# A change to a kernel

A Trainium2 kernel in raw Bass. Each change is traced through the code before it is run; then its result is given, and at the end why.

## The inputs

From the reference program:

~~~python
D_MODEL = 1024
BATCH = 1
SEQ = 256
DEPTH = 2
N_MEM = 256
HEAD_DIM = 64
MIX_WIDTH = 3 * D_MODEL // 4
MIX_HEADS = MIX_WIDTH // HEAD_DIM
MEM_HEADS = 4
MEM_WIDTH = MEM_HEADS * HEAD_DIM
NSA_KV_GROUPS = 4
NSA_GROUP_SIZE = MIX_HEADS // NSA_KV_GROUPS
KV_WIDTH = NSA_KV_GROUPS * HEAD_DIM
CMP_BLOCK = 32
CMP_STRIDE = 16
CMP_HIDDEN = 2 * HEAD_DIM
SEL_BLOCK = 64
SEL_TOPN = 16
WINDOW = 512
NSA_Q_BLOCK = 64
FORCE_SCORE = 1.0e4
NSA_IN = MIX_WIDTH + 6 * KV_WIDTH + 3 * MIX_HEADS + MEM_WIDTH
DECAY_LORA = 64
ICLR_LORA = 64
GATE_LORA = 160
RW_SHIFT = 3 * MIX_WIDTH + DECAY_LORA + ICLR_LORA + GATE_LORA
RW_IN = RW_SHIFT + MEM_WIDTH
GN_EPS = 64e-5
FFN_HIDDEN = -(-8 * D_MODEL // (3 * 256)) * 256
N_NSA = (DEPTH + 1) // 2
N_RWKV = DEPTH // 2
RMS_EPS = 1e-6
NEG_INF = -1e30
DEPTH_2 = 1
CHUNK = 128
N_SGU_GROUPS = 8
SGU_WIDTH = D_MODEL
SGU_GROUP_DIM = SGU_WIDTH // N_SGU_GROUPS
N_HEADS = 8
HEAD_DIM_2 = 128
ATTN_WIDTH = N_HEADS * HEAD_DIM_2
Q_BLOCK = 128
def setup_inputs(seed=0):
    out = dict(first_inputs(seed))
    for name, value in second_inputs(seed + 1).items():
        if name != "x":
            out[name + "_2"] = value
    return out
def setup_inputs(seed=0):
    import zlib
    import numpy as np
    out = dict(_drawn_inputs(seed))
    spreads = {}
    factors = {'norm_mem': 7.099,
     'rw_w2': 50.981,
     'rw_k_k': 24.576,
     'rw_lnx_b': 14.573,
     'nsa_gate_b': 3.416,
     'rw_a2': 3.084,
     'rw_k_a': 6.412,
     'rw_lnx_w': 7.101}
    for name, (base, spread) in spreads.items():
        noise = np.random.default_rng([zlib.crc32(name.encode()), seed]).standard_normal(out[name].shape)
        drawn = base * np.exp(spread * noise) if base else spread * noise
        out[name] = __import__('jax').numpy.asarray(drawn.astype(out[name].dtype))
    for name, factor in factors.items():
        out[name] = (out[name] * factor).astype(out[name].dtype)
    return out
~~~

## The kernel

This version passes the check below. Parts that the changes do not touch are left out, as marked.

~~~python
import math
from contextlib import ExitStack
import numpy as np
import concourse.bass as bass
from concourse import mybir
F32 = mybir.dt.float32
F32R = mybir.dt.float32r
ALU = mybir.AluOpType
ACT = mybir.ActivationFunctionType
AX = mybir.AxisListType
P = 128
D = 1024
S = 256
QT = S // P
KT = D // P
DH = 64
H = 12
# ... lines 18 to 25 left out
NT = H * DH // P
EPS = 1e-6
GN_EPS = 64e-5
# ... lines 29 to 33 left out
SPLITS = 2
PIECES = 2
SLOT = 2048
# ... lines 37 to 49 left out
def shape_constants():
    i = np.arange(P)[:, None]
    t = np.arange(P)[None, :]
    parts = {}
    parts["ident"] = (i == t)
    same = (i // CH) == (t // CH)
    parts["wkv_mask"] = np.concatenate([same & (i < t), same & (i <= t)], 1)
# ... lines 57 to 62 stand in the diff
    for qt in range(QT):
        k = np.arange((qt + 1) * P)[None, :]
        d = (qt * P + i) - k
        dist.append(np.where(d >= 0, -d, NEG))
        causal.append(np.where(d >= 0, 0.0, NEG))
# ... lines 68 to 72 left out
    for qt in range(QT):
        d = qt * P + i - end
        dist[:, qt] = np.where(d >= 0, -d, NEG)
        mask[:, qt] = (d >= 0) & (np.arange(16)[None, :] < NCMP)
    parts["cmp_dist"] = dist.reshape(P, -1)
    parts["cmp_mask"] = mask.reshape(P, -1)
    slopes = np.array([[[SLOPES[head_of(p, j)] for j in range(NT)]] * QT for p in range(2)])
# ... lines 80 to 85 stand in the diff
        cols += a.shape[1]
    return at, np.ascontiguousarray(np.concatenate([np.asarray(a, np.float32) for a in parts.values()], 1))
VEC = {}
for _n, _k in (("norm1", 16), ("norm_mem", 16), ("norm2", 16), ("mix_pre_g_2", 8), ("ffn_pre_g_2", 8),
# ... lines 90 to 98 left out
def build(nc, T, out, ctx):
# ... lines 100 to 102 left out
    def sem(name):
        if name not in sems:
            sems[name] = ctx.enter_context(nc.semaphore(name))
        return sems[name]
    CAT, cst_np = shape_constants()
    base = (nc.sbuf_base + 63) // 64 * 64
    fixed_at = [0]
    def place(name, n, at=None, dtype=F32):
        if at is None:
            column = fixed_at[0]
            fixed_at[0] += (n + 7) // 8 * 8
        else:
            column = SHARED + at
        assert base + 4 * (column + n) <= nc.sbuf_usable_end
        return nc.alloc_sbuf_tensor_at(name, [P, n], dtype, offset=base + 4 * column)[:, :]
    ring = place("ring", RING * SLOT)
    x_res = place("x_res", QT * D)
# ... lines 120 to 126 stand in the diff
    vmem1 = place("vmem1", QT * 256)
    qmem = place("qmem", 2 * S)
    sbuf_s = place("sbuf_s", 2 * 512)
    sbuf_p = place("sbuf_p", 2 * 512)
    sbuf_pt = place("sbuf_pt", 2 * 512)
    zshift = place("zshift", 2 * 2 * (S + 1))
# ... lines 133 to 139 stand in the diff
    w_lo = place("w_lo", SPLITS * SLOT, W_LO, F32R)
    FREE = 2 * SPLITS * SLOT
    hT_hi = place("hT_hi", FT * S, FREE, F32R)
    hT_lo = place("hT_lo", FT * S, FREE + FT * S, F32R)
# ... lines 144 to 148 left out
    fm = (tiles(act_hi), tiles(act_lo))
    hT = (tiles(hT_hi), tiles(hT_lo))
    def C(name, rows=P):
        o, n = CAT[name]
        return cst[0:rows, o:o + n]
    ident = C("ident")
    def V(name, i, j=0):
        o, _ = VEC[name]
        return vec[:, o + i:o + i + 1]
    arena_at = [0]
    def take(n):
        a = arena[:, arena_at[0]:arena_at[0] + n]
        arena_at[0] += n
        assert arena_at[0] <= ARENA
        return a
# ... lines 164 to 169 left out
    arena_at[0] = HT_END
# ... lines 171 to 173 left out
    arena_at[0] = FREE
# ... lines 175 to 192 left out
    arena_at[0] = MEM = (arena_at[0] + 7) // 8 * 8
# ... lines 194 to 204 left out
    mem_fm = [tuple(tiles(place(f"mem{l}_{part}", KT * S, MEM + (2 * l + m) * KT * S, F32R))
                    for m, part in enumerate(("hi", "lo"))) for l in range(2)]
    arena_at[0] = 0
# ... lines 208 to 216 stand in the diff
    lora = take(3 * S).rearrange("p (i t) -> p i t", i=3)
    iclr = take(NT * S).rearrange("p (i t) -> p i t", i=NT)
    sg = take(NT * S).rearrange("p (i t) -> p i t", i=NT)
    csum = take(NT * S).rearrange("p (i t) -> p i t", i=NT)
    e_in = take(NT * S).rearrange("p (i t) -> p i t", i=NT)
    kk = take(NT * S).rearrange("p (i t) -> p i t", i=NT)
    e_neg = rows_tm[:, 0:NT * S].rearrange("p (i t) -> p i t", i=NT)
    arena_at[0] = AFTER
    sc = take(H * 512).rearrange("p (u b t) -> p u b t", u=H, b=4)
    tt = take(H * P).rearrange("p (u t) -> p u t", u=H)
    tmat = take(2 * 512).rearrange("p (b u t) -> p b u t", b=2, u=4)
    emat = take(2 * 512).rearrange("p (b u t) -> p b u t", b=2, u=4)
    cmat = take(2 * 512).rearrange("p (b u t) -> p b u t", b=2, u=4)
    cmat3 = take(512)
    kbv_tm = take(3 * H * DH).rearrange("p (w c) -> p w c", w=3)
    p_end = tiny(NT * 4).rearrange("p (i c) -> p i c", i=NT)
    y_fm = rows_tm[:, 0:NT * S].rearrange("p (i t) -> p i t", i=NT)
    y0 = sbuf_s[:, 0:H * DH]
    u_tm = sbuf_p[:, 0:H * DH]
    state = sbuf_pt[:, 0:2 * NT * DH].rearrange("p (b i v) -> p b i v", b=2, i=NT)
    cross = zdelta.rearrange("p (q c) -> p q c", q=QT)
# ... lines 238 to 244 stand in the diff
    ems = [emat[:, 0], emat[:, 1], zshift[:, 512:1024].rearrange("p (u t) -> p u t", u=4)]
    cms = [cmat[:, 0], cmat[:, 1], cmat3.rearrange("p (u t) -> p u t", u=4)]
    VEC_DMAS, SMALL_DMAS = len(VEC) + 1, 4
    arena_at[0] = L2_START
# ... lines 249 to 254 left out
    arena_at[0] = FREE
# ... lines 256 to 265 left out
    narrow = zdelta[:, 0:S]
# ... lines 267 to 272 left out
    def unit(name, banks=1, slot=None, upper=False):
        number[name] = len(number)
        uses[name] = []
        for _ in range(banks):
            b = 4 + turn_of[1] % 4 if upper else turn_of[0] % 4
            turn_of[upper] += 1
            uses[name].append((b, fills[b]))
            fills[b] += 1
        if slot:
            slots.append((name, slot))
# ... lines 283 to 333 left out
    for j in range(4):
        unit(f"wo0_{j}", 4 if j == 0 else 0, slot_rows(T["w_o"][0], j))
    ffn_units("f0", T["w_ffn_in"][0], 0, T["w_ffn_in"][0], FFN, T["w_ffn_out"][0])
    rw = T["rw_w_in"][0]
    for j in range(10):
# ... lines 339 to 347 stand in the diff
            for h in range(2):
                unit(f"tr{pr}_{w}_{h}", 1, upper=True)
        for u in range(H):
            unit(f"sc{pr}_{u}", 1, upper=True)
# ... lines 352 to 360 left out
        for c in (2 * pr, 2 * pr + 1):
            if c:
                unit(f"z{c}c", 2, upper=True)
            unit(f"u{c}c", 2)
            if c < 3:
                unit(f"h{c}c", 1, upper=True)
# ... lines 367 to 375 stand in the diff
    ffn_units("f1", T["w_ffn_in"][1], 0, T["w_ffn_in"][1], FFN, T["w_ffn_out"][1])
    w2in = T["w_in_2"][0]
    unit("wsT0"), unit("wsT1")
# ... lines 379 to 407 left out
    split_no = {name: m for m, name in enumerate(split_names)}
# ... lines 409 to 418 left out
    unit_done = sem("unit_done")
    slot_landed = [sem(f"slot_landed{r}") for r in range(RING)]
    bank_free = [sem(f"bank_free{b}") for b in range(8)]
    def bank_of(name, i=0):
        return bank[uses[name][i][0]]
    def filled(name):
        return unit_done, number[name] + 1
    def evacuated(name, i=0):
        b, before = uses[name][i]
        return bank_free[b], before + 1
    def counter(name):
        return {"step": name, "counts": {}, "last": None}
    def tick(own, name=None):
        name = name or own["step"]
        own["counts"][name] = own["counts"].get(name, 0) + 1
        own["last"] = (sem(name), own["counts"][name])
        return sem(name)
    def freed(own, name, i=0):
        b, before = uses[name][i]
        own["last"] = (bank_free[b], before + 1)
        return bank_free[b]
    def last(own):
        return own["last"]
# ... lines 442 to 449 left out
    for n, (kind, _) in enumerate(heads):
# ... lines 451 to 477 left out
    cst_d = T["shape_constants"]
    vec_loads = []
    for name, (row, k) in VEC.items():
        src = T[name]
# ... lines 482 to 491 left out
    def _(sp):
        sp.dma_start(x_tm, T["x"][0].rearrange("(q p) c -> p q c", p=P)).then_inc(sem("x_in"), 16)
        sp.wait_ge(sem("vec_zero"), 1)
        for dst, src in vec_loads[1::2]:
            sp.dma_start(dst, src).then_inc(sem("vec_in"), 16)
        for n, (name, loads) in enumerate(slots):
            if n >= RING:
# ... lines 499 to 505 stand in the diff
            if name == "f1_in4":
                sp.wait_ge(unit_done, number["f1_in0"] + 1)
                for gn, g in GAIN.items():
                    src = T[gn].rearrange("(a c) -> a c", a=1) if gn == "final_norm" else T[gn]
                    sp.dma_start(gains[:, g, :], src.to_broadcast((P, D))).then_inc(sem("gains_in"), 16)
                sp.dma_start(ws_raw, T["w_spatial_2"][0].rearrange("g t s -> t g s")).then_inc(sem("ws_in"), 16)
# ... lines 512 to 514 left out
            if name == "q0":
                for v in range(2):
                    sp.dma_start(cmp_w1[:, v], T["nsa_cmp_w1"][0, v].rearrange("(a b) d e -> (b d) a e", b=2)).then_inc(sem("cmp_in"), 16)
            if name == "q2":
                sp.wait_ge(sem("fm_full"), 4)
                sp.dma_start(tm, T["mem"][0].rearrange("(q p) c -> p q c", p=P)).then_inc(sem("mem_in"), 16)
        sp.wait_ge(sem("y_done"), 1)
        sp.dma_start(out[0].rearrange("(q p) c -> p q c", p=P), tm).then_inc(sem("y_out"), 16)
        sp.wait_ge(sem("y_out"), 16)
    @block.gpsimd
    def _(pool):
        own = counter("pool_step")
# ... lines 527 to 532 stand in the diff
                for gi in range(3):
                    if pr or s > 2:
                        prev = (pr, MERGES[MERGES.index(s) - 1]) if s > 2 else (0, 32)
                        pool.wait_ge(*filled(f"e{prev[0]}_{prev[1]}_{gi}"))
                    pool.tensor_tensor(
                        cms[gi], sc[:, gi * 4:(gi + 1) * 4, 0, :],
                        C(f"merge{s}").unsqueeze(1).to_broadcast((P, 4, P)), ALU.mult).then_inc(tick(own, "merge_part"), 1)
    @block.tensor
    def _(pe):
        def begin(name):
            for b, before in uses.get(name, ()):
                if before:
                    pe.wait_ge(bank_free[b], before)
# ... lines 546 to 548 left out
        def piece(name, i):
            pe.wait_ge(sem("lo_ready"), PIECES * split_no[name] + i + 1)
# ... lines 551 to 554 left out
        def fm_unit(name, act):
# ... lines 556 to 566 left out
            ins.then_inc(unit_done, 1)
        def tm_unit(name, act):
# ... lines 569 to 580 left out
            ins.then_inc(unit_done, 1)
        def turn_narrow(name, n):
# ... lines 583 to 587 left out
            ins.then_inc(unit_done, 1)
        def row_unit(tag, j, n, act):
# ... lines 590 to 611 left out
            ins.then_inc(unit_done, 1)
# ... lines 613 to 668 left out
        def attention(which, between=None):
# ... lines 670 to 821 left out
                pe.wait_ge(sem("cst_in"), 16)
# ... lines 823 to 830 left out
        def hidden_layer(v):
# ... lines 832 to 840 left out
            ins.then_inc(unit_done, 1)
# ... lines 842 to 856 left out
        ins.then_inc(unit_done, 1)
# ... lines 858 to 863 left out
        ins.then_inc(unit_done, 1)
# ... lines 865 to 868 left out
        for p in range(2):
# ... lines 870 to 876 left out
            ins.then_inc(unit_done, 1)
# ... lines 878 to 881 left out
        for j in range(8):
# ... lines 883 to 887 left out
            ins.then_inc(unit_done, 1)
        pe.wait_ge(*evacuated("vcb"))
        for j in range(4):
# ... lines 891 to 899 left out
            ins.then_inc(unit_done, 1)
# ... lines 901 to 917 left out
        to_fm("tm_ready", 4)
        fm_ready()
        for j in range(10):
# ... lines 921 to 927 stand in the diff
                begin(f"{n}_{j}")
                for a in range(2):
                    i = 2 * j + a
                    ins = pe.matmul(bank_of(f"{n}_{j}")[:, a * S:(a + 1) * S], rw_wa2[r, i * P:(i + 1) * P],
                                    lora[r, 0, :], start=True, stop=True)
                ins.then_inc(unit_done, 1)
        for j in range(3):
            begin(f"g2_{j}")
            for a in range(2):
                i = 2 * j + a
                o = bank_of(f"g2_{j}")[:, a * S:(a + 1) * S]
# ... lines 939 to 951 stand in the diff
        pe.wait_ge(sem("o_read"), 32)
        for a in range(2):
            for qt in range(QT):
                ins = pe.transpose(bank_of("crT")[:, a * S + qt * P:a * S + (qt + 1) * P],
# ... lines 956 to 975 stand in the diff
        ffn("f1")
        for j in range(2):
            begin(f"wsT{j}")
# ... lines 979 to 981 left out
            ins.then_inc(unit_done, 1)
# ... lines 983 to 1000 left out
        pe.matmul(o[0:NFH, P:S], logf[:, 1, :], C("tri"), start=False, stop=True).then_inc(unit_done, 1)
# ... lines 1002 to 1004 left out
        for j in range(4):
# ... lines 1006 to 1011 left out
            ins.then_inc(unit_done, 1)
# ... lines 1013 to 1028 left out
    def _(act):
        own = counter("act_step")
        tiles2 = lambda a: a.rearrange("p i t -> p (i t)")
        copy = ACT.Identity
        o, n = CAT["ident"]
        act.dma_start(cst[:, o:o + n], cst_d[:, o:o + n]).then_inc(sem("ident_in"), 16)
        act.wait_ge(sem("vec_zero"), 1)
        for dst, src in vec_loads[0::2]:
            act.dma_start(dst, src).then_inc(sem("vec_in"), 16)
        def squares(r, src):
            if last(own):
                act.wait_ge(*last(own))
            act.activation(sbuf_p, src[:, 0, :], ACT.Square, accum_out=ssq[:, r, 0:1]).then_inc(tick(own, "sq_act"), 1)
        def root(r):
            act.wait_ge(sem("ms_ready"), r + 1)
            act.activation(rms[:, r, :], ssq[:, r, :], ACT.Sqrt).then_inc(tick(own, "rt_ready"), 1)
# ... lines 1045 to 1047 left out
        for p in range(2):
            act.dma_start(pos_rows[0:2 * CMP_BLOCK, p * DH:(p + 1) * DH],
                          T["nsa_cmp_pos"][0].rearrange("v l d -> (v l) d")).then_inc(sem("pos_in"), 16)
        act.dma_start(pos_rows[64:72, :], T["b_spatial_2"][0]).then_inc(sem("pos_in"), 16)
        smalls = [
            (cmp_w2[:, 0:DH], T["nsa_cmp_w2"][0, 0]), (cmp_w2[:, DH:2 * DH], T["nsa_cmp_w2"][0, 1]),
            (gate_b, T["nsa_gate_b"].to_broadcast((P, 3 * H))),
            (b_forget, T["b_forget_2"].to_broadcast((P, NFH)))]
# ... lines 1056 to 1062 stand in the diff
            fm_event[0] += 1
            for j in range(4):
                act.wait_ge(sem("fm_full"), 4 * e + j + 1)
                for k in (2 * j, 2 * j + 1):
# ... lines 1067 to 1074 left out
        def ahead(name):
            split_to(split_end(name))
        def split_to(end):
            while split_at[0] < end:
                m = split_at[0]
                split_at[0] += 1
                new = split_names[m]
                r, v = landed[new]
                act.wait_ge(slot_landed[r], v)
                if m >= SPLITS:
                    act.wait_ge(*filled(split_names[m - SPLITS]))
                for lo, hi in pieces(new):
                    act.activation(w_hi[:, (m % SPLITS) * SLOT + lo:(m % SPLITS) * SLOT + hi],
                                   ring[:, r * SLOT + lo:r * SLOT + hi], copy).then_inc(tick(own, "hi_ready"), 1)
        def evac(name, dst, func=copy, scale=1.0, src=None):
            act.wait_ge(*filled(name))
            act.activation(dst, bank_of(name)[:, :] if src is None else src, func, scale=scale).then_inc(freed(own, name), 1)
# ... lines 1092 to 1106 left out
        def copy_pt(n):
# ... lines 1108 to 1111 left out
            act.activation(sbuf_pt[:, (n % 2) * 512:(n % 2) * 512 + w], pt_bank[:, 0:w], copy).then_inc(tick(own, "pt_copied"), 1)
        def attention(which, between=None):
# ... lines 1114 to 1121 left out
        def high_hidden(tag, j):
            act.wait_ge(*evacuated(f"{tag}_in{j}"))
            act.activation(hT[0][:, j, :], hidden[:, j % 2, :], copy).then_inc(tick(own, "hidden_hi"), 1)
# ... lines 1125 to 1132 left out
        def ffn(tag, base):
            for j in range(FT):
                ahead(f"{tag}_in{j}")
                act.wait_ge(*filled(f"{tag}_in{j}"))
# ... lines 1137 to 1146 left out
        def queries(j):
            ahead(f"q{j}")
            act.wait_ge(*filled(f"q{j}"))
# ... lines 1150 to 1153 left out
            ins.then_inc(freed(own, f"q{j}"), 1)
        ahead("kc"), ahead("vc")
        act.wait_ge(sem("cst_in"), 16)
# ... lines 1157 to 1162 left out
        for v in range(2):
            if v:
                ahead("vs")
            act.wait_ge(*filled(f"hid{v}"))
            act.activation(hid[:, v, :], bank_of(f"hid{v}")[:, 0:4 * NCMP],
                           ACT.Gelu_apprx_tanh).then_inc(freed(own, f"hid{v}"), 1)
# ... lines 1169 to 1217 left out
        act.activation(lora[0:32, 2, :], lora[0:32, 2, :], ACT.Sigmoid).then_inc(tick(own, "lora_ready"), 1)
        for n, dst, b0 in (("w2", sg, "rw_w0"), ("a2", iclr, "rw_a0")):
            for j in range(3):
                act.wait_ge(*filled(f"{n}_{j}"))
# ... lines 1222 to 1229 stand in the diff
        act.activation(flat(e_neg), flat(csum), ACT.Exp, scale=C0).then_inc(tick(own, "exps_ready"), 1)
        act.wait_ge(sem("cexc_ready"), 1)
        act.activation(flat(sg), flat(sg), ACT.Exp, scale=-C0).then_inc(tick(own, "exps_ready"), 1)
        attention("mem1")
        act.wait_ge(*filled("crT"))
        act.activation(fm[0][:, 6:8, :], two("crT"), copy).then_inc(tick(own, "cross_hi"), 1)
        for pr in range(2):
# ... lines 1237 to 1243 left out
            for q in range(2):
                c = 2 * pr + q
                rq = slice(q * CH, (q + 1) * CH)
                act.wait_ge(*filled(f"u{c}c"))
                for p in range(2):
                    act.activation(u_tm[rq, p * 384:(p + 1) * 384], bank_of(f"u{c}c", p)[rq, 0:384], copy).then_inc(freed(own, f"u{c}c", p), 1)
                if c:
                    act.wait_ge(*filled(f"oi{c}c"))
                    act.wait_ge(sem("yzero_ready"), 1)
                    for p in range(2):
                        r = slice(p * DH, (p + 1) * DH)
# ... lines 1255 to 1266 stand in the diff
        root(4)
        ahead("wo1_3")
        from_banks([(fm, lambda k: ("norm2", 8 + k))])
# ... lines 1270 to 1278 left out
        part = lambda dst, j: dst[:, :, j * 256:(j + 1) * 256]
        for name, dst in (("sv", v_n), ("su", u_g)):
            for j in range(4):
                linear((f"{name}{j}",), {f"{name}{j}": (part(dst, j), ACT.Gelu_apprx_tanh, 1.0, two(f"{name}{j}"))})
                if name == "su" and j == 0:
                    act.wait_ge(sem("lnvar_ready"), 1)
                    act.activation(mv[:, 4:6], mv[:, 4:6], ACT.Sqrt).then_inc(tick(own, "lnstd_ready"), 1)
# ... lines 1286 to 1318 left out
    def _(dve):
        own = counter("dve_step")
        flat = lambda a: a.rearrange("p i t -> p (i t)")
        def mean_square(r, src):
            dve.tensor_tensor_reduce(out=sbuf_s[:, :], in0=src[:, 1, :], in1=src[:, 1, :], scale=1.0, scalar=0.0,
                                              op0=ALU.mult, op1=ALU.add, accum_out=ssq[:, r, 1:2]).then_inc(tick(own), 1)
            dve.wait_ge(*last(own))
            dve.wait_ge(sem("sq_act"), r + 1)
            dve.tensor_scalar(ssq[:, r, :], ssq[:, r, :], 1.0 / D, EPS, ALU.mult, ALU.add).then_inc(tick(own, "ms_ready"), 1)
        def inverse(r):
            dve.wait_ge(sem("rt_ready"), r + 1)
            dve.reciprocal(rms[:, r, :], rms[:, r, :]).then_inc(tick(own), 1)
# ... lines 1331 to 1363 left out
        def ahead(name):
            split_to(split_end(name))
        def split_to(end):
            while split_at[0] < end:
                m = split_at[0]
                split_at[0] += 1
                new = split_names[m]
                r, _ = landed[new]
                for i, (lo, hi) in enumerate(pieces(new)):
                    dve.wait_ge(sem("hi_ready"), PIECES * m + i + 1)
                    c = slice((m % SPLITS) * SLOT + lo, (m % SPLITS) * SLOT + hi)
                    dve.tensor_tensor(w_lo[:, c], ring[:, r * SLOT + lo:r * SLOT + hi], w_hi[:, c].bitcast(F32),
                                      ALU.subtract).then_inc(tick(own, "lo_ready"), 1)
# ... lines 1377 to 1384 left out
        def evac(name, dst, src=None):
            dve.wait_ge(*filled(name))
            dve.tensor_copy(dst, bank_of(name)[:, :] if src is None else src).then_inc(freed(own, name), 1)
# ... lines 1388 to 1438 left out
        def attention(which, between=None):
# ... lines 1440 to 1518 left out
        dve.tensor_tensor(sv[:, :, 0:NCMP], sv[:, :, 0:NCMP],
                          C("slopes").unsqueeze(2).to_broadcast((P, 24, NCMP)), ALU.mult).then_inc(tick(own, "scmp_ready"), 1)
        dve.wait_ge(*filled("glT"))
        dve.wait_ge(sem("small_in"), 16 * SMALL_DMAS)
        dve.tensor_tensor(gates, two("glT")[:, :, 0:3 * H], gate_b.unsqueeze(1).to_broadcast((P, QT, 3 * H)),
                          ALU.add).then_inc(freed(own, "glT"), 1)
        dve.wait_ge(sem("ecmp_ready"), 1)
        dve.tensor_reduce(c_cmp, sv[:, :, 0:NCMP], AX.X, ALU.add).then_inc(tick(own), 1)
# ... lines 1527 to 1534 left out
        dve.reciprocal(c_cmp, c_cmp).then_inc(tick(own), 1)
# ... lines 1536 to 1543 left out
        for j in range(4):
            p, qt = divmod(j, 2)
            dve.wait_ge(*filled(f"oc{j}"))
# ... lines 1547 to 1552 left out
            ins.then_inc(freed(own, f"oc{j}"), 1)
# ... lines 1554 to 1575 left out
        for j in range(11):
# ... lines 1577 to 1581 left out
            dve.tensor_tensor(zd[rows, 0:n, :], z[rows, 0:n, 0:S], z[rows, 0:n, 1:S + 1], ALU.subtract).then_inc(tick(own), 1)
# ... lines 1583 to 1590 left out
        dve.wait_ge(*filled("qm1"))
        for i in range(NT):
            dve.tensor_scalar(kk[:, i, :], kraw[:, i, :], V("rw_k_k", i), None, ALU.mult).then_inc(tick(own), 1)
        dve.wait_ge(*last(own))
        dve.tensor_tensor(kk_sq, kk, kk, ALU.mult).then_inc(tick(own, "sumsrc_ready"), 1)
        for j in range(3):
            dve.wait_ge(*evacuated(f"w2_{j}"))
            for i in (2 * j, 2 * j + 1):
                ins = dve.tensor_tensor_scan(csum[:, i, :], C("chunk_keep"), sg[:, i, :], 0.0, ALU.mult, ALU.add)
# ... lines 1600 to 1613 stand in the diff
        dve.wait_ge(*last(own))
        dve.scalar_tensor_tensor(out=flat(kraw), in0=flat(csum), scalar=1.0, in1=flat(kraw),
                                          op0=ALU.add, op1=ALU.mult).then_inc(tick(own), 1)
        dve.wait_ge(*last(own))
# ... lines 1618 to 1620 left out
        ins.then_inc(tick(own, "sumsrc_ready"), 1)
# ... lines 1622 to 1631 left out
        dve.memset(y_fm[:, :, 0:CH], 0.0).then_inc(tick(own, "yzero_ready"), 1)
        for j in range(3):
            dve.wait_ge(*filled(f"bs_{j}"))
            t = slice(2 * j, 2 * j + 2)
            dve.tensor_tensor(bonus[:, t, :], two(f"bs_{j}"), v_fm[:, t, :], ALU.mult).then_inc(freed(own, f"bs_{j}"), 1)
        attention("mem1")
        dve.wait_ge(sem("cross_hi"), 1)
        dve.tensor_tensor(fm[1][:, 6:8, :], two("crT"), fm[0][:, 6:8, :].bitcast(F32),
                          ALU.subtract).then_inc(freed(own, "crT"), 1)
        wmask = C("wkv_mask").unsqueeze(1).to_broadcast((P, 2, S))
        for pr in range(2):
# ... lines 1643 to 1645 left out
            for u in range(H):
                dve.wait_ge(*filled(f"sc{pr}_{u}"))
                dve.tensor_tensor(sc[:, u].rearrange("p (c b) t -> p c (b t)", c=2), two(f"sc{pr}_{u}"),
                                           wmask, ALU.mult).then_inc(freed(own, f"sc{pr}_{u}"), 1)
            dve.wait_ge(*last(own))
            for gi in range(3):
                us = slice(4 * gi, 4 * gi + 4)
                dve.tensor_tensor(tt[:, us, :], sc[:, us, 0, :],
                                           C("merge1").unsqueeze(1).to_broadcast((P, 4, P)), ALU.mult).then_inc(tick(own), 1)
                dve.wait_ge(*last(own))
                dve.tensor_tensor(tt[:, us, :], tt[:, us, :],
                                             ident.unsqueeze(1).to_broadcast((P, 4, P)), ALU.add).then_inc(tick(own, "tt_init"), 1)
            for p in range(2):
                evac(f"y0{pr}_{p}", y0[:, p * 384:(p + 1) * 384], src=bank_of(f"y0{pr}_{p}")[:, 0:384])
            for s in MERGES:
                for gi in range(3):
                    name = f"t{pr}_{s}_{gi}"
                    dve.wait_ge(*filled(name))
                    us = slice(4 * gi, 4 * gi + 4)
                    v4 = lambda b: b[:, :].rearrange("p (u t) -> p u t", u=4)
                    dve.tensor_tensor(tt[:, us, :], v4(bank_of(name, 0)), tt[:, us, :], ALU.add).then_inc(freed(own, name, 0), 1)
                    if s < 32:
                        dve.tensor_tensor(tms[gi], v4(bank_of(name, 1)), tms[gi], ALU.add).then_inc(freed(own, name, 1), 1)
                dve.wait_ge(*last(own))
            for q in range(2):
                c = 2 * pr + q
                rq = slice(q * CH, (q + 1) * CH)
                if c:
                    dve.wait_ge(*filled(f"z{c}c"))
                    for p in range(2):
                        y = y0[rq, p * 384:(p + 1) * 384]
                        dve.tensor_tensor(y, bank_of(f"z{c}c", p)[rq, 0:384], y, ALU.add).then_inc(freed(own, f"z{c}c", p), 1)
                if c < 3:
                    dve.wait_ge(*filled(f"h{c}c"))
# ... lines 1680 to 1682 left out
                    if c:
                        dve.tensor_tensor(new, h, state[:, c % 2], ALU.add).then_inc(freed(own, f"h{c}c"), 1)
                        dve.wait_ge(*last(own))
                        dve.tensor_tensor(new, new, decay, ALU.mult).then_inc(tick(own, "state_ready"), 1)
                    else:
                        dve.tensor_tensor(new, h, decay, ALU.mult).then_inc(freed(own, f"h{c}c"), 1)
            dve.wait_ge(*filled(f"oo{pr}"))
# ... lines 1690 to 1693 left out
            for a in range(2):
                y = y_fm[:, 3 * a:3 * a + 3, tok]
                dve.tensor_tensor(y, bank_of(f"oo{pr}", a)[:, 0:384].rearrange("p (i t) -> p i t", i=3), y,
                                           ALU.add).then_inc(freed(own, f"oo{pr}", a), 1)
        dve.wait_ge(*last(own))
        for j in range(3):
            dve.wait_ge(*filled(f"gm_{j}"))
# ... lines 1701 to 1728 stand in the diff
        ahead("wo1_3")
        from_banks([(fm, lambda k: ("norm2", 8 + k))])
        ffn("f1", FT)
        residual("f1_out0", f"f1_out{FT // 2 - 1}")
# ... lines 1733 to 1735 left out
        for j in range(2):
            dve.wait_ge(*filled(f"wsT{j}"))
            dve.tensor_tensor(wsT[:, 4 * j:4 * j + 4, :],
                                       bank_of(f"wsT{j}")[:, :].rearrange("p (g t) -> p g t", g=4),
                                       C("tri").unsqueeze(1).to_broadcast((P, 4, P)), ALU.mult).then_inc(freed(own, f"wsT{j}"), 1)
# ... lines 1741 to 1756 left out
        dve.tensor_scalar(mv[:, 4:6], mvv[:, :, 1], EPS, None, ALU.add).then_inc(tick(own, "lnvar_ready"), 1)
        dve.wait_ge(sem("lnstd_ready"), 1)
        dve.reciprocal(mv[:, 4:6], mv[:, 4:6]).then_inc(tick(own), 1)
        dve.wait_ge(*last(own))
        for qt in range(QT):
            dve.tensor_scalar(v_n[:, qt, :], v_n[:, qt, :], mvv[:, qt, 0:1], mv[:, 4 + qt:5 + qt],
                                       ALU.subtract, ALU.mult).then_inc(tick(own), 1)
# ... lines 1764 to 1770 left out
        dve.wait_ge(*filled("sfT"))
        dve.tensor_tensor(tmpf[:, 0], two("sfT")[:, :, 0:NFH],
                                   b_forget.unsqueeze(1).to_broadcast((P, QT, NFH)), ALU.add).then_inc(freed(own, "sfT"), 1)
# ... lines 1774 to 1780 left out
        dve.tensor_tensor(logf, tmpf[:, 0], tmpf[:, 1], ALU.subtract).then_inc(tick(own, "logf_ready"), 1)
# ... lines 1782 to 1788 left out
        dve.wait_ge(*filled("cc"))
        dve.tensor_scalar(ccum[0:NFH, :], bank_of("cc")[0:NFH, 0:S], -1.0, None, ALU.mult).then_inc(freed(own, "cc"), 1)
        for j in range(4):
            dve.wait_ge(*evacuated(f"su{j}"))
        for j in range(4):
            dve.wait_ge(*filled(f"sgu{j}"))
# ... lines 1795 to 1800 left out
            ins.then_inc(freed(own, f"sgu{j}"), 1)
# ... lines 1802 to 1834 left out
def kernel(**inputs):
# ... lines 1836 to 1847 left out
    tensors["shape_constants"] = nc.dram_tensor("shape_constants", constants.shape, F32, kind="ExternalInput").ap()
# ... lines 1849 to 1852 left out
~~~

## The check

Each version is built for the chip and then run in the instruction-level simulator with its race detector on. The run must end, and the outputs must be finite and agree with the reference within bounds. A version can fail by a data race, a semaphore race, a deadlock, NaN or inf, wrong values, a read of memory that it has not written, or a refusal by the build. The simulator fills memory that was never written with NaN and refuses most reads of bytes that still belong to an earlier tile.

## Change 1, to the kernel above

~~~diff
--- before.py
+++ after.py
@@ -57,6 +57,8 @@
     for s in (1, 2, 4, 8, 16, 32):
         parts[f"merge{s}"] = (i // (2 * s) == t // (2 * s)) & (i % (2 * s) < s) & (t % (2 * s) >= s)
     parts["head_ones"] = (i // DH) == (t // DH)
+    heads_of = 2 * np.arange(NT)[None, :, None] + i[:, :, None] // DH
+    parts["head_sel"] = (heads_of == np.arange(H)[None, None, :]).reshape(P, -1)
     parts["tri"] = i <= t
     parts["ones"] = np.ones((P, P))
     dist, causal = [], []
@@ -80,6 +82,7 @@
     parts["slopes"] = np.broadcast_to(slopes.reshape(1, -1), (P, 2 * QT * NT))
     parts["q_scale"] = np.concatenate([np.repeat(DH ** -0.5 / slopes[p, 0:1], DH, 0) for p in range(2)], 0)
     parts["dup"] = np.concatenate([i == p * DH + t % DH for p in range(2)], 1)
+    parts["head_back"] = (2 * np.arange(NT)[None, :, None] + t[:, None, :] // DH == i[:, :, None]).reshape(P, -1)
     at, cols = {}, 0
     for name, a in parts.items():
         at[name] = (cols, a.shape[1])
@@ -120,7 +123,8 @@
     act_hi = place("act_hi", KT * S, dtype=F32R)
     act_lo = place("act_lo", KT * S, dtype=F32R)
     rows_tm = place("rows_tm", QT * D)
-    cst = place("cst", cst_np.shape[1])
+    CONSTANTS = CAT["head_back"][0]
+    cst = place("cst", CONSTANTS)
     vec = place("vec", P)
     cmp_w2 = place("cmp_w2", 2 * DH)
     kmem1 = place("kmem1", 2 * S)
@@ -133,7 +137,7 @@
     zdelta = place("zdelta", 2 * S)
     small = place("small", 512)
     SHARED = fixed_at[0]
-    ARENA = 28728
+    ARENA = 28672
     arena = place("arena", ARENA, 0)
     W_HI, W_LO = 0, SPLITS * SLOT
     w_hi = place("w_hi", SPLITS * SLOT, W_HI, F32R)
@@ -208,9 +212,10 @@
     ar = take(NT * 2 * 2 * P).rearrange("p (i c b t) -> p i c b t", i=NT, c=2, b=2)
     b_fm = take(NT * S).rearrange("p (i t) -> p i t", i=NT)
     k_fm = take(NT * S).rearrange("p (i t) -> p i t", i=NT)
+    v_fm = take(NT * S).rearrange("p (i t) -> p i t", i=NT)
+    arena_at[0] = max(arena_at[0], FREE)
     g_fm = take(NT * S).rearrange("p (i t) -> p i t", i=NT)
     bonus = take(NT * S).rearrange("p (i t) -> p i t", i=NT)
-    v_fm = take(NT * S).rearrange("p (i t) -> p i t", i=NT)
     AFTER = arena_at[0]
     r_fm = take(NT * S).rearrange("p (i t) -> p i t", i=NT)
     kraw = take(NT * S).rearrange("p (i t) -> p i t", i=NT)
@@ -238,7 +243,9 @@
     zt = arena[:, AFTER:AFTER + NT * S].rearrange("p (i t) -> p i t", i=NT)
     kk_sq = b_fm
     mix_fm = zt
-    arena_at[0] = ARENA - 3 * H * DH
+    assert arena_at[0] <= ARENA - 4 * H * DH
+    arena_at[0] = ARENA - 4 * H * DH
+    head_back = take(H * DH)
     rw_wa2 = take(H * DH)
     rw_g2 = take(2 * H * DH)
     tms = [tmat[:, 0], tmat[:, 1], zshift[:, 0:512].rearrange("p (u t) -> p u t", u=4)]
@@ -339,9 +346,9 @@
         unit(f"z{j}", 1, slot_cols(rw, j * 256, (j + 1) * 256))
     unit("z10", 1, slot_cols(rw, 2560, 2560 + P))
     unit("qm1", 1, slot_cols(rw, 2592, 2848))
-    for n in ("w2", "a2", "g2", "kn", "bs"):
-        for j in range(3):
-            unit(f"{n}_{j}")
+    for n in ("w2", "a2", "g2", "kn", "kb", "bs"):
+        for j in range(3 if n != "kn" else 1):
+            unit(f"{n}_{j}" if n != "kn" else n)
     unit("crT")
     for pr in range(2):
         for w in range(3):
@@ -367,9 +374,9 @@
             if c:
                 unit(f"oi{c}c", 2, upper=True)
         unit(f"oo{pr}", 2)
-    for n in ("gm", "gv"):
-        for j in range(3):
-            unit(f"{n}_{j}")
+    for n in ("gm", "gv", "gr"):
+        for j in range(3 if n != "gv" else 1):
+            unit(f"{n}_{j}" if n != "gv" else n)
     align()
     for j in range(4):
         unit(f"wo1_{j}", 4 if j == 0 else 0, slot_rows(T["w_o"][1], j))
@@ -499,7 +506,7 @@
                 sp.wait_ge(sem("lo_ready"), PIECES * (n - RING + 1))
             if name == "f0_in4":
                 sp.wait_ge(*filled("f0_in0"))
-                for dst, src in ((rw_wa2[0:DH, :], T["rw_w2"][0]), (rw_wa2[DH:P, :], T["rw_a2"][0]),
+                for dst, src in ((head_back[0:H, :], cst_d[0:H, CONSTANTS:]), (rw_wa2[0:DH, :], T["rw_w2"][0]), (rw_wa2[DH:P, :], T["rw_a2"][0]),
                                  (rw_g2[:, 0:MW], T["rw_g2"][0, 0:P]),
                                  (rw_g2[0:32, MW:2 * MW], T["rw_g2"][0, P:P + 32])):
                     sp.dma_start(dst, src).then_inc(sem("lora_in"), 16)
@@ -527,6 +534,10 @@
         pool.memset(vec_rows, 0.0).then_inc(tick(own, "vec_zero"), 1)
         pool.wait_ge(sem("csum_ready"), 1)
         pool.tensor_tensor(sg, csum, sg, ALU.subtract).then_inc(tick(own, "cexc_ready"), 1)
+        pool.wait_ge(*evacuated("bs_2"))
+        for i in range(NT):
+            ins = pool.tensor_scalar(bonus[:, i, :], bonus[:, i, :], V("rw_lnx_b", i), None, ALU.add)
+        ins.then_inc(tick(own, "bonus_ready"), 1)
         for pr in range(2):
             pool.wait_ge(*evacuated(f"sc{pr}_{H - 1}"))
             for s in MERGES:
@@ -921,7 +932,7 @@
             fm_unit(f"z{j}", fm)
         fm_unit("z10", fm)
         fm_unit("qm1", fm)
-        pe.wait_ge(sem("lora_in"), 64)
+        pe.wait_ge(sem("lora_in"), 80)
         pe.wait_ge(sem("lora_ready"), 3)
         for n, r in (("w2", slice(0, DH)), ("a2", slice(DH, P))):
             for j in range(3):
@@ -939,13 +950,29 @@
                 pe.matmul(o, rw_g2[:, i * P:(i + 1) * P], lora[:, 1, :], start=True, stop=False)
                 ins = pe.matmul(o, rw_g2[0:32, MW + i * P:MW + (i + 1) * P], lora[0:32, 2, :], start=False, stop=True)
             ins.then_inc(unit_done, 1)
-        for n, src in (("kn", kk_sq), ("bs", bonus)):
-            pe.wait_ge(sem("sumsrc_ready"), 1 if n == "kn" else 2)
+        def head_sums(name, src, ready, step):
+            begin(name)
+            for i in range(NT):
+                pe.wait_ge(sem(ready), 1 + step * (i // 2))
+                ins = pe.matmul(bank_of(name)[0:H, 0:S], C("head_sel")[:, i * H:(i + 1) * H], src[:, i, :],
+                                start=(i == 0), stop=(i == NT - 1))
+            ins.then_inc(unit_done, 1)
+        def head_spread(tag):
             for j in range(3):
-                begin(f"{n}_{j}")
-                ins = pe.matmul(bank_of(f"{n}_{j}")[:, :], C("head_ones"),
-                                src[:, 2 * j:2 * j + 2, :].rearrange("p a t -> p (a t)"), start=True, stop=True)
+                begin(f"{tag}_{j}")
+                for a in range(2):
+                    i = 2 * j + a
+                    ins = pe.matmul(bank_of(f"{tag}_{j}")[:, a * S:(a + 1) * S],
+                                    head_back[0:H, i * P:(i + 1) * P], narrow[0:H, :], start=True, stop=True)
                 ins.then_inc(unit_done, 1)
+        head_sums("kn", kk_sq, "sumsrc_ready", 0)
+        pe.wait_ge(sem("knorm_ready"), 1)
+        head_spread("kb")
+        pe.wait_ge(sem("sumsrc_ready"), 2)
+        for j in range(3):
+            begin(f"bs_{j}")
+            pe.matmul(bank_of(f"bs_{j}")[:, :], C("head_ones"),
+                      bonus[:, 2 * j:2 * j + 2, :].rearrange("p a t -> p (a t)"), start=True, stop=True).then_inc(unit_done, 1)
         pe.wait_ge(*evacuated("qm1"))
         attention("mem1")
         begin("crT")
@@ -956,20 +983,19 @@
                                    cross[:, qt, a * P:(a + 1) * P], ident)
         ins.then_inc(unit_done, 1)
         wkv()
-        for n in ("gm", "gv"):
-            if n == "gm":
-                for a in range(2):
-                    pe.wait_ge(*evacuated("oo1", a))
-            else:
-                pe.wait_ge(sem("squares_ready"), 1)
-            for j in range(3):
-                src = y_fm if n == "gm" else zt
-                begin(f"{n}_{j}")
-                pe.matmul(bank_of(f"{n}_{j}")[:, :], C("head_ones"),
-                              src[:, 2 * j:2 * j + 2, :].rearrange("p a t -> p (a t)"), start=True, stop=True).then_inc(unit_done, 1)
+        for a in range(2):
+            pe.wait_ge(*evacuated("oo1", a))
+        for j in range(3):
+            begin(f"gm_{j}")
+            pe.matmul(bank_of(f"gm_{j}")[:, :], C("head_ones"),
+                      y_fm[:, 2 * j:2 * j + 2, :].rearrange("p a t -> p (a t)"), start=True, stop=True).then_inc(unit_done, 1)
+        head_sums("gv", zt, "squares_ready", 1)
+        pe.wait_ge(sem("rstd_ready"), 1)
+        head_spread("gr")
         pe.wait_ge(*evacuated("crT"))
-        pe.wait_ge(sem("mix1_lo"), 1)
         for j in range(4):
+            if j < 3:
+                pe.wait_ge(sem("mix1_lo"), j + 1)
             row_unit("wo1_", j, 4, fm)
         to_fm("tm_ready", 5)
         fm_ready()
@@ -1056,7 +1082,7 @@
         for dst, src in smalls:
             act.dma_start(dst, src).then_inc(sem("small_in"), 16)
         assert o == 0
-        act.dma_start(cst[:, n:], cst_d[:, n:]).then_inc(sem("cst_in"), 16)
+        act.dma_start(cst[:, n:], cst_d[:, n:CONSTANTS]).then_inc(sem("cst_in"), 16)
         fm_event = [0]
         def from_banks(outs):
             e = fm_event[0]
@@ -1222,8 +1248,7 @@
                 act.activation(dst[:, 2 * j, :], bank_of(f"{n}_{j}")[:, 0:S], ACT.Sigmoid, bias=V(b0, 2 * j))
                 act.activation(dst[:, 2 * j + 1, :], bank_of(f"{n}_{j}")[:, S:2 * S], ACT.Sigmoid,
                                         bias=V(b0, 2 * j + 1)).then_inc(freed(own, f"{n}_{j}"), 1)
-        for j in range(3):
-            evac(f"kn_{j}", k_fm[:, 2 * j:2 * j + 2, :].rearrange("p a t -> p (a t)"), ACT.Sqrt)
+        evac("kn", narrow[0:H, :], ACT.Sqrt, src=bank_of("kn")[0:H, 0:S])
         act.wait_ge(sem("csum_ready"), 1)
         flat = lambda a: a.rearrange("p i t -> p (i t)")
         act.activation(flat(e_in), flat(csum), ACT.Exp, scale=-C0).then_inc(tick(own, "exps_ready"), 1)
@@ -1255,12 +1280,18 @@
                         act.activation(
                             y_fm[r, :, c * CH:(c + 1) * CH],
                             bank_of(f"oi{c}c", p)[r, 0:384].rearrange("p (i t) -> p i t", i=NT), copy).then_inc(freed(own, f"oi{c}c", p), 1)
+        act.wait_ge(*filled("oo1"))
+        split_to(split_no["wo1_0"] + 1)
         for j in range(3):
-            act.wait_ge(*evacuated(f"gv_{j}"))
-        act.activation(flat(zt), flat(zt), ACT.Sqrt).then_inc(tick(own, "gstd_ready"), 1)
-        act.wait_ge(sem("mix1_ready"), 1)
-        ahead("qm1")
-        act.activation(fm[0][:, 0:NT, :], mix_fm, copy).then_inc(tick(own, "mix1_hi"), 1)
+            act.wait_ge(*evacuated(f"gm_{j}"))
+            act.activation(flat(zt[:, 2 * j:2 * j + 2, :]), flat(y_fm[:, 2 * j:2 * j + 2, :]),
+                           ACT.Square).then_inc(tick(own, "squares_ready"), 1)
+        split_to(split_no["wo1_1"] + 1)
+        act.wait_ge(*evacuated("gv"))
+        act.activation(narrow[0:H, :], narrow[0:H, :], ACT.Sqrt).then_inc(tick(own, "gstd_ready"), 1)
+        for j in range(3):
+            act.wait_ge(sem("mix1_ready"), j + 1)
+            act.activation(fm[0][:, 2 * j:2 * j + 2, :], mix_fm[:, 2 * j:2 * j + 2, :], copy).then_inc(tick(own, "mix1_hi"), 1)
         rows_ahead("wo1")
         act.wait_ge(*evacuated("wo1_0", 1))
         squares(4, x_tm)
@@ -1600,14 +1631,15 @@
         ins.then_inc(tick(own, "csum_ready"), 1)
         for j in range(3):
             evac(f"g2_{j}", g_fm[:, 2 * j:2 * j + 2, :].rearrange("p a t -> p (a t)"))
+        dve.wait_ge(*evacuated("kn"))
+        dve.tensor_scalar(narrow[0:H, :], narrow[0:H, :], 1e-12, None, ALU.max).then_inc(tick(own), 1)
+        dve.wait_ge(*last(own))
+        dve.reciprocal(narrow[0:H, :], narrow[0:H, :]).then_inc(tick(own, "knorm_ready"), 1)
         for j in range(3):
-            dve.wait_ge(*evacuated(f"kn_{j}"))
-        dve.tensor_scalar(flat(k_fm), flat(k_fm), 1e-12, None, ALU.max).then_inc(tick(own), 1)
-        dve.wait_ge(*last(own))
-        dve.reciprocal(flat(k_fm), flat(k_fm)).then_inc(tick(own), 1)
-        dve.wait_ge(*last(own))
-        dve.scalar_tensor_tensor(out=flat(kk), in0=flat(kk), scalar=-1.0, in1=flat(k_fm),
-                                          op0=ALU.mult, op1=ALU.mult).then_inc(tick(own), 1)
+            dve.wait_ge(*filled(f"kb_{j}"))
+            part = flat(kk[:, 2 * j:2 * j + 2, :])
+            dve.scalar_tensor_tensor(out=part, in0=part, scalar=-1.0, in1=bank_of(f"kb_{j}")[:, :],
+                                     op0=ALU.mult, op1=ALU.mult).then_inc(freed(own, f"kb_{j}"), 1)
         dve.wait_ge(sem("exps_ready"), 3)
         for i in range(NT):
             dve.tensor_scalar(csum[:, i, :], iclr[:, i, :], 1.0, V("rw_k_a", i), ALU.subtract, ALU.mult).then_inc(tick(own), 1)
@@ -1701,28 +1733,30 @@
             t = slice(2 * j, 2 * j + 2)
             dve.scalar_tensor_tensor(out=flat(y_fm[:, t, :]), in0=bank_of(f"gm_{j}")[:, :],
                                               scalar=-1.0 / DH, in1=flat(y_fm[:, t, :]), op0=ALU.mult, op1=ALU.add).then_inc(freed(own, f"gm_{j}"), 1)
-        dve.wait_ge(*last(own))
-        dve.tensor_tensor(zt, y_fm, y_fm, ALU.mult).then_inc(tick(own, "squares_ready"), 1)
+        split_to(split_no["wo1_0"] + 1)
+        dve.wait_ge(*filled("gv"))
+        dve.tensor_scalar(narrow[0:H, :], bank_of("gv")[0:H, 0:S], 1.0 / DH, GN_EPS,
+                          ALU.mult, ALU.add).then_inc(freed(own, "gv"), 1)
+        dve.wait_ge(sem("gstd_ready"), 1)
+        dve.reciprocal(narrow[0:H, :], narrow[0:H, :]).then_inc(tick(own, "rstd_ready"), 1)
+        dve.wait_ge(sem("bonus_ready"), 1)
         for j in range(3):
-            dve.wait_ge(*filled(f"gv_{j}"))
-            dve.tensor_scalar(flat(zt[:, 2 * j:2 * j + 2, :]), bank_of(f"gv_{j}")[:, :], 1.0 / DH, GN_EPS,
-                                       ALU.mult, ALU.add).then_inc(freed(own, f"gv_{j}"), 1)
-        dve.wait_ge(sem("gstd_ready"), 1)
-        dve.reciprocal(flat(zt), flat(zt)).then_inc(tick(own), 1)
-        dve.wait_ge(*last(own))
-        dve.tensor_tensor(y_fm, y_fm, zt, ALU.mult).then_inc(tick(own), 1)
-        dve.wait_ge(*last(own))
-        for i in range(NT):
-            dve.tensor_scalar(y_fm[:, i, :], y_fm[:, i, :], V("rw_lnx_w", i), V("rw_lnx_b", i),
-                                       ALU.mult, ALU.add).then_inc(tick(own), 1)
-        dve.wait_ge(*last(own))
-        dve.tensor_tensor(y_fm, y_fm, bonus, ALU.add).then_inc(tick(own), 1)
-        dve.wait_ge(*last(own))
-        dve.tensor_tensor(mix_fm, y_fm, g_fm, ALU.mult).then_inc(tick(own, "mix1_ready"), 1)
-        ahead("qm1")
-        dve.wait_ge(sem("mix1_hi"), 1)
-        dve.tensor_tensor(fm[1][:, 0:NT, :], mix_fm, fm[0][:, 0:NT, :].bitcast(F32),
-                          ALU.subtract).then_inc(tick(own, "mix1_lo"), 1)
+            dve.wait_ge(*filled(f"gr_{j}"))
+            for i in (2 * j, 2 * j + 1):
+                ins = dve.scalar_tensor_tensor(out=y_fm[:, i, :], in0=bank_of(f"gr_{j}")[:, (i % 2) * S:(i % 2 + 1) * S],
+                                               scalar=V("rw_lnx_w", i), in1=y_fm[:, i, :], op0=ALU.mult, op1=ALU.mult)
+            ins.then_inc(freed(own, f"gr_{j}"), 1)
+            dve.wait_ge(*last(own))
+            ts = slice(2 * j, 2 * j + 2)
+            dve.tensor_tensor(y_fm[:, ts, :], y_fm[:, ts, :], bonus[:, ts, :], ALU.add).then_inc(tick(own), 1)
+            dve.wait_ge(*last(own))
+            dve.tensor_tensor(mix_fm[:, ts, :], y_fm[:, ts, :], g_fm[:, ts, :], ALU.mult).then_inc(tick(own, "mix1_ready"), 1)
+        for j in range(3):
+            dve.wait_ge(sem("mix1_hi"), j + 1)
+            ts = slice(2 * j, 2 * j + 2)
+            dve.tensor_tensor(fm[1][:, ts, :], mix_fm[:, ts, :], fm[0][:, ts, :].bitcast(F32),
+                              ALU.subtract).then_inc(tick(own, "mix1_lo"), 1)
+        split_to(split_no["wo1_1"] + 1)
         rows_ahead("wo1")
         residual("wo1_0", "wo1_3")
         rms_norm(4, x_tm, tm)
~~~

### Trace

1. Hunks in order.
- Constants: `head_sel` (72 columns) and `head_back` (768 columns, last) are added.
- `cst` stops at `CONSTANTS`; `ARENA` goes from 28728 to 28672.
- `v_fm` moves below `FREE`; `g_fm` and `bonus` move to `FREE` or above. `head_back` joins the arena tail.
- Units: `kn` shrinks to 1, `kb` gets 3, `gv` shrinks to 1, `gr` gets 3.
- SP: a fifth `lora_in` DMA. Pool: `bonus` gains `rw_lnx_b`.
- PE: `lora_in` 80, `head_sums`, `head_spread`, `mix1_lo` per piece.
- ACT: `kn` to `narrow`, squares, early weight splits, per-piece `mix1_hi`.
- DVE: `knorm_ready`, kk from PSUM, `rstd_ready`, per-piece mix.

2. Do the selector shapes hold? `heads_of` is (1,6,1)+(128,1,1), giving (128,6,1). Compared with 12 heads it is (128,6,12), so 72 columns. Slice i, `[:, i*H:(i+1)*H]`, is [128,12] and marks heads 2i and 2i+1. `head_back` is (1,6,128) against (128,1,1), so 768 columns; row h is 1 where 2i+t//64 equals h. Both directions are the right mapping.

3. Is `head_back` loaded? The DMA takes `cst_d[0:H, CONSTANTS:]`, [12,768], because the part is last. The destination `head_back[0:H, :]` is also [12,768]. SP now issues 5 DMAs, 80 counts, and PE waits for 80 before either spread. The ACT load is `cst_d[:, n:CONSTANTS]`, matching `cst[:, n:]`, and `head_sel` lies inside it.

4. Arena sums. `ar` 0..3072, `b_fm` to 4608, `k_fm` to 6144, `v_fm` to 7680, then FREE = 2*2*2048 = 8192. `g_fm` ends at 9728, `bonus` at 11264 = AFTER. The first layout adds 7*1536+768 = 11520, ending at 22784. The second adds 6144+1536+3*1024+512+2304 = 13568, ending at 24832. The assert asks for at most 28672-3072 = 25600 and holds. The tail takes 768+768+1536 = 3072, exactly to 28672.

5. Total SBUF. `cst` grows by 72 columns and the arena shrinks by 56, so 16 columns or 64 bytes net, up to rounding. RING and several constant parts are left out, so the exact total cannot be formed. Any other users of the 56 removed columns would also be in left-out lines.

6. Can the lower tail start, 25600, hit a live FFN buffer? hT ends at 8192+2*5632 = 19456, which leaves 6144 columns before it. The buffers after HT_END are in left-out lines. The load still waits `filled("f0_in0")`, which follows the NSA layer's output.

7. Kn path. PE accumulates six matmuls with start only at i=0 into partitions 0..11, columns 0..255. ACT evacuates with Sqrt into `narrow[0:H]`; DVE waits `evacuated("kn")`, clamps, waits its own step, takes the reciprocal and ticks `knorm_ready`. PE waits for that and spreads. Each spread bank gets two start=True matmuls on disjoint 256-column halves. The Trainium skill's PSUM page says `first_mm` clears bits and not data, so the first half survives. DVE waits `filled(kb_j)`, with one PSUM input and one SBUF input, which is legal.

8. The removed waits around kk: does anything read kk stale? The csum `tensor_scalar` steps follow, then `wait_ge(*last(own))`, which covers the earlier DVE steps. `kk_sq` is `b_fm`; its PE read is finished once `kn` is filled, and DVE has waited for its evacuation. `k_fm` no longer holds the norm, and kk now takes it from `kb`, so no printed read still wants it.

9. `narrow` aliases `cross` in `zdelta`. Does attention overwrite it while PE spreads? DVE waits all three `kb` fills before `attention("mem1")`. Attention's own writer lines are left out, but PE reaches its attention only after the spreads. At `gv`, `narrow` is written after `filled("gv")`, which PE issues after the crT transposes. That alias is ordered both times.

10. Bank rotation. Lower units now run w2, a2, g2 (9), kn (1), kb (3), bs (3), crT. kn reuses a2_2's bank, evacuated by ACT before. kb_0..2 reuse the g2 banks, which DVE evacuates before `knorm_ready`. bs_0 follows kn's bank; bs_1 and bs_2 follow kb_0 and kb_1, freed before `sumsrc_ready` 2 can arrive. gm, gv, gr match the PE order, and each fill has one free: kn by ACT, kb, gv and gr by DVE. Upper rotation is untouched. No cycle appears, and each bank count is met only in sequence.

11. Pool on `bonus`. It waits `evacuated("bs_2")`, a DVE step after bs_0 and bs_1 on a strict FIFO. Six slices follow and the last ticks `bonus_ready`; DVE waits 1 before reading. PE's read of the old `bonus` ended with `filled("bs_2")`. Operands are SBUF only, with a [P,1] scalar. DVE's waits on the `e` chain need Pool later, but DVE frees bs before that, so no loop forms.

12. Early weight splits write arena 0..8192. ACT first waits `filled("oo1")`, so ar, b_fm, k_fm have had their last printed PE consumers, and v_fm was consumed for `bonus` and the earlier transposes. g_fm and bonus, still needed by the mix, start at 8192, so the new layout protects them. wo1_1 has m-2 = qm1, already filled, if the names are consecutive. DVE's w_lo waits `hi_ready`; it evacuates gm before its first split, and ACT's first split does not need gm.

13. Squares. ACT waits `evacuated(gm_j)` and writes zt slice j; ticks are 1, 2, 3. `head_sums` waits 1,1,2,2,3,3 for i=0..5. zt covers sc's first 1536 columns, whose wkv readers end with oo1. DVE fills `narrow` from gv, ACT waits `evacuated("gv")` and takes Sqrt, DVE waits `gstd_ready` 1, reciprocal, `rstd_ready` 1, PE spreads gr.

14. Final mix, j=0, 1, 2. DVE scales y_fm slices, the second ticks, DVE waits it, adds bonus, waits, writes mix_fm and ticks j+1. mix_fm is zt; its PE reads ended at gv. ACT's reads of y_fm ended before `squares_ready` 3. ACT waits `mix1_ready` j+1, writes fm[0]; DVE waits `mix1_hi` j+1 and writes fm[1]. PE waits `mix1_lo` 1, 2, 3 for wo1_0..2, and the crT part for wo1_3 is evacuated. DVE splits wo1_1's low part only after mix lo, and PE's wo1_0 does not need it. The algebra (y*rstd*w + bonus + b)*g equals the old one.

15. Weighing: no race, cycle or wrong operand appears. The riskiest access is ACT's early split over the wkv buffers, closed by `act.wait_ge(*filled("oo1"))` and by g_fm and bonus starting at FREE. The remaining doubt is the 64-byte SBUF growth and the left-out arena users. The forecast is that this version passes.

Verdict before the run: it passes the check (chance of passing: 82 in 100).

### Result

The version failed with a data race.

~~~text
RaceCondition: Single-core race (core 0)
WRITE(arena_66) without proper synchronization with prior op READ(w_lo_68) which is PE instruction #2885, but this WRITE is only synchronized with PE instructions through #2882.
Prior Instruction I-3853 :  PE Matmult out=[dt.float32@bank3_set:[[512, 128], [1, 256]]] in=[dt.float32r@act_hi_51_set:[[2048, 128], [1, 256]], dt.float32r@w_lo_68_set+2048:[[4096, 128], [1, 128]]] start_tensor_calc=False stop_tensor_calc=False tile_size=(128, 128) tile_position=(0, 0) 
Current Instruction I-12690 : DVE TensorScalarPtr wait:S[dve_step]>=122 out=[dt.float32@arena_66_set+6144:[[28672, 128], [1, 256]]] in=[dt.float32@zdelta_64_set:[[512, 128], [1, 256]], dt.float32@vec_55_set+118:[[128, 128], [1, 1]], dt.float32@zshift_63_set+1:[[1028, 128], [1, 256]]] op0=AluOpType.mult reverse0=False op1=AluOpType.add reverse1=False apply_transpose=False is_tensor_scalar_addr=False is_scalar_tensor_tensor=True is_tensor_tensor_scan=False negate_second_output=False 
~~~

## Trying a fix

The message sets a PE read of `w_lo+2048` against a later DVE write of `arena+6144`. `W_LO` is 4096, so both start at arena column 6144. `ar`, `b_fm` and `k_fm` end there, and the change puts `v_fm` next, below `FREE`. The write combines `zdelta` and `zshift`, so it likely stores a shifted projection. It is ordered only through PE #2882, while #2885 still reads weights; the printed DVE wait for `qm1` comes after that loop. `v_fm` must start at 8192 or above. Moving it alone raises `AFTER` to 12800 and the wkv layout to 26368, beyond the assert's 25600. `cmat` is first written by Pool after score evacuations and is dead before `oo1` completes. It can use the hole, ending the layout at 25344; `tt`, `tmat` and `emat` keep their places relative to `AFTER`.

~~~diff
--- before.py
+++ after.py
@@ -213,6 +213,7 @@
     b_fm = take(NT * S).rearrange("p (i t) -> p i t", i=NT)
     k_fm = take(NT * S).rearrange("p (i t) -> p i t", i=NT)
+    cmat = take(2 * 512).rearrange("p (b u t) -> p b u t", b=2, u=4)
+    arena_at[0] = max(arena_at[0], FREE)
     v_fm = take(NT * S).rearrange("p (i t) -> p i t", i=NT)
-    arena_at[0] = max(arena_at[0], FREE)
     g_fm = take(NT * S).rearrange("p (i t) -> p i t", i=NT)
     bonus = take(NT * S).rearrange("p (i t) -> p i t", i=NT)
@@ -232,5 +233,4 @@
     tmat = take(2 * 512).rearrange("p (b u t) -> p b u t", b=2, u=4)
     emat = take(2 * 512).rearrange("p (b u t) -> p b u t", b=2, u=4)
-    cmat = take(2 * 512).rearrange("p (b u t) -> p b u t", b=2, u=4)
     cmat3 = take(512)
     kbv_tm = take(3 * H * DH).rearrange("p (w c) -> p w c", w=3)
~~~

`v_fm` now occupies 8192 to 9728, clear of both weight buffers, while `g_fm` and `bonus` end at 12800. The first layout ends at 24320 and the second at 25344, so the assert holds. The new overlap to watch is `kbv_tm`, which starts 1024 columns earlier relative to `AFTER` and covers more of `kk`; it already covered the last tile of `kk`. Left-out readers and a second fault further on remain the risk, but passing is more likely. Chance of passing: 80 in 100.

The patched version passed the check.

The run confirms that the build accepts the new layout and that the detector finds no race; the patched version was not run on a chip. The patch cures the fault by placement and adds no wait. It keeps the change's parts, giving up only the low place of `v_fm`. That `cmat` is dead before `oo1` completes, and that `kk` is dead where `kbv_tm` now covers more of it, rests partly on left-out readers.

## Why change 1 failed

The Trainium skill's architecture page gives the deciding rule: engines are unsynchronized without semaphores, and unsynced access to one memory is a real hazard. Before the change `v_fm` stood at 9216, above `FREE`, so its writes needed no order against the weight reads. A chip could feed overwritten weights to the matmul; not run.

The trace in hindsight. The sums of step 4 are right, but the question was missed there. It wrote "`k_fm` to 6144, `v_fm` to 7680, then FREE = 2*2*2048 = 8192" and used the figures only for space totals. It never asked whether the first write of each tensor below `FREE` comes after the projection's matmuls.

The z loop (`for j in range(11)` with `zd`, `z`) stands before `dve.wait_ge(*filled("qm1"))`. Before the change the 1536 columns after `k_fm` belonged to `g_fm`, whose evacuation comes after that wait. The exact `v_fm` write is not printed, but its place in the z loop could be expected.

Step 12 tested the overlap only at the other end of life, for the `wo1` splits, and credited the new layout with protecting `g_fm` and `bonus`. It never asked which weights are still being read when `v_fm` is written. Step 15 was therefore false in saying that no race appears, and it named the wrong access as the riskiest.

To carry over. When a change moves a buffer onto memory that has other users, compute which bytes overlap. Then see that its first write is ordered after the earlier users' last accesses, and that its own last access is ordered before the next user's first write.
